# A change to a kernel

A Trainium2 kernel in raw Bass. Each change is traced through the code before it is run; then its result is given, and at the end why.

## The inputs

From the reference program:

~~~python
D_MODEL = 1024
BATCH = 1
SEQ = 256
DEPTH = 2
DEC_BATCH = 8
DEC_SEQ = 1
PAST_LEN = 2048
PAGE_SIZE = 128
D_A = D_MODEL // 2
H_A = 4
DK_A = D_A // H_A
DV_A = D_A // H_A
D_B = D_MODEL // 2
NB_B = 4
BS_B = D_B // NB_B
CONV_W = 4
RG_C = 8.0
H_C = 4
D_C = D_MODEL // 2
DK_C_TOT = D_MODEL // 4
DK_C = DK_C_TOT // H_C
DV_C = D_C // H_C
GATE_RANK = 16
GLA_TAU = 16.0
CHUNK = 64
FFN_DIM = 2816
N_SUB = 3
EPS = 1e-6
IN_SPLITS = (D_A, D_A, D_A, D_A, D_B, D_B, DK_C_TOT, DK_C_TOT, D_C, D_C, GATE_RANK, D_MODEL, D_MODEL, D_MODEL)
N_IN = sum(IN_SPLITS)
kernel_name = 'hybrid_hgrn2_rglru_gla_macaron_adaln_step'
_drawn_inputs = setup_inputs
def setup_inputs(seed: int = 0) -> dict:
    key = jax.random.key(seed)
    ks = iter(jax.random.split(key, 40))
    nrm = lambda shape, s: s * jax.random.normal(next(ks), shape, jnp.float32)
    a0 = jax.random.uniform(next(ks), (DEPTH, D_B), jnp.float32, minval=0.9, maxval=0.999)
    return {
        'x_prompt': nrm((BATCH, SEQ, D_MODEL), 1.0),
        'x_sample': nrm((DEC_BATCH, DEC_SEQ, D_MODEL), 1.0),
        'c_prompt': nrm((BATCH, D_MODEL), 1.0),
        'c_sample': nrm((DEC_BATCH, D_MODEL), 1.0),
        'state_hgrn': nrm((DEPTH, DEC_BATCH, H_A, DK_A, DV_A), 1.0),
        'state_conv': nrm((DEPTH, DEC_BATCH, CONV_W - 1, D_B), 1.0),
        'state_rglru': nrm((DEPTH, DEC_BATCH, D_B), 0.5),
        'state_gla': nrm((DEPTH, DEC_BATCH, H_C, DK_C, DV_C), 1.0),
        'w_ada': nrm((DEPTH, D_MODEL, N_SUB * 3 * D_MODEL), D_MODEL ** -0.5),
        'b_ada': nrm((DEPTH, N_SUB * 3 * D_MODEL), 0.02),
        'norm_gain': 1.0 + nrm((DEPTH, N_SUB, D_MODEL), 0.02),
        'w_ffn_in': nrm((DEPTH, 2, D_MODEL, 2 * FFN_DIM), D_MODEL ** -0.5),
        'w_ffn_out': nrm((DEPTH, 2, FFN_DIM, D_MODEL), FFN_DIM ** -0.5),
        'w_in': nrm((DEPTH, D_MODEL, N_IN), D_MODEL ** -0.5),
        'hgrn_lb_logits': nrm((DEPTH, D_A), 0.1),
        'hgrn_norm': 1.0 + nrm((DEPTH, DV_A), 0.02),
        'conv_w': nrm((DEPTH, CONV_W, D_B), CONV_W ** -0.5),
        'conv_b': nrm((DEPTH, D_B), 0.02),
        'rg_wa': nrm((DEPTH, NB_B, BS_B, BS_B), BS_B ** -0.5),
        'rg_ba': nrm((DEPTH, D_B), 0.02),
        'rg_wx': nrm((DEPTH, NB_B, BS_B, BS_B), BS_B ** -0.5),
        'rg_bx': nrm((DEPTH, D_B), 0.02),
        'rg_lambda': jnp.log(a0) - jnp.log1p(-a0),
        'gla_w_alpha': nrm((DEPTH, GATE_RANK, DK_C_TOT), GATE_RANK ** -0.5),
        'gla_b_alpha': nrm((DEPTH, DK_C_TOT), 0.02),
        'gla_norm': 1.0 + nrm((DEPTH, DV_C), 0.02),
        'w_br_a': nrm((DEPTH, D_A, D_MODEL), D_A ** -0.5),
        'w_br_b': nrm((DEPTH, D_B, D_MODEL), D_B ** -0.5),
        'w_br_c': nrm((DEPTH, D_C, D_MODEL), D_C ** -0.5),
        'w_out': nrm((DEPTH, D_MODEL, D_MODEL), D_MODEL ** -0.5),
        'final_norm': 1.0 + nrm((D_MODEL,), 0.02),
    }
def setup_inputs(seed=0):
    import zlib
    import numpy as np
    out = dict(_drawn_inputs(seed))
    spreads = {}
    factors = {'hgrn_norm': 4.955,
     'conv_b': 2.745,
     'rg_ba': 8.0,
     'rg_bx': 7.784,
     'gla_b_alpha': 4.283,
     'gla_norm': 5.151,
     'final_norm': 2.765}
    for name, (base, spread) in spreads.items():
        noise = np.random.default_rng([zlib.crc32(name.encode()), seed]).standard_normal(out[name].shape)
        drawn = base * np.exp(spread * noise) if base else spread * noise
        out[name] = __import__('jax').numpy.asarray(drawn.astype(out[name].dtype))
    for name, factor in factors.items():
        out[name] = (out[name] * factor).astype(out[name].dtype)
    return out
~~~

## The kernel

This version passes the check below. Parts that the changes do not touch are left out, as marked.

~~~python
import concourse.bass as bass
from concourse import mybir
from contextlib import ExitStack
F = mybir.dt.float32
FR = mybir.dt.float32r
I32 = mybir.dt.int32
ACT = mybir.ActivationFunctionType
ALU = mybir.AluOpType
P = 128
D = 1024
KT = D // P
T, NB = 256, 8
NT = T + NB
NL = 2
FFN = 2816
FT = FFN // P
H = 4
EPS = 1e-6
SLOTS, RAW, LOOK, UC = 4, 6, 3, 1024
WARM = 10
U_IN, U_OUT, U_MIX = 2 * FT, 3 * KT, 84
OUT_K = (8, 8, 6)
BASE = {}
_at = 0
for _name, _n in (("in0", U_IN), ("out0", U_OUT), ("mix", U_MIX), ("in1", U_IN), ("out1", U_OUT)):
    BASE[_name] = _at
    _at += _n
UNITS = _at
ADA_BLOCKS = [(0, 0), (0, 1)]
ADA_FIRST = {}
def plan_ada():
    for l in range(NL):
        for stage, places, blocks in (
                ("in0", (7, 17, 27, 37), [(l, 2), (l, 3)]),
                ("out0", (7, 15), [(l, 4)]),
                ("mix", (10, 22, 34, 46, 60, 70), [(l, 5), (l, 6), (l, 7)]),
                ("in1", (7, 17, 27, 37), [(l, 8), (l + 1, 0)]),
                ("out1", (7, 15), [(l + 1, 1)])):
            blocks = [b for b in blocks if b[0] < NL]
            for n, place in enumerate(places[:2 * len(blocks)]):
                ADA_FIRST[(l, stage, place)] = 8 * len(ADA_BLOCKS) + 4 * n
            ADA_BLOCKS.extend(blocks)
plan_ada()
def ada_done(l, stage, place):
    n = ADA_FIRST.get((l, stage, place))
    return None if n is None or n % 8 == 0 else n // 8
def load_order():
    out = [("a", n) for n in range(4)] + [("m", n) for n in range(LOOK)] + [("a", n) for n in range(4, 16)]
    for l in range(NL):
        for stage, count in (("in0", U_IN), ("out0", U_OUT), ("mix", U_MIX), ("in1", U_IN), ("out1", U_OUT)):
            for k in range(count):
                n = l * UNITS + BASE[stage] + k
                if n >= LOOK:
                    out.append(("m", n))
                if (l, stage, k) in ADA_FIRST:
                    out += [("a", ADA_FIRST[(l, stage, k)] + i) for i in range(4)]
    return out
LOADS = load_order()
LOAD_AT = {load: c for c, load in enumerate(LOADS)}
HEAD = dict(sq=0, ms=1, weigh=1, root=1, inverse=1, spread=2, scaled=2, high=3, low=3)
HEAD_AT = dict(A=59, C=67)
C_AQ, C_AF, C_AI, C_AG, C_BX, C_BG = 0, 512, 1024, 1536, 2048, 2560
C_CQ, C_CK, C_CV, C_CG, C_CA, C_MA, C_MB, C_MC = 3072, 3328, 3584, 4096, 4608, 4624, 5648, 6672
def mixer_units():
    out = []
    for kind, n in (("f", 4), ("q", 4), ("i", 4)):
        out += [("in", kind, j) for j in range(n)]
    out += [("ca", "ca", 0), ("ca", "ca", 1)]
    for kind, n in (("cq", 2), ("ck", 2), ("cv", 4), ("bx", 4), ("bg", 4)):
        out += [("in", kind, j) for j in range(n)]
    out += [("rg", "wa", 0), ("rg", "wx", 0)]
    for kind, n in (("cg", 4), ("ag", 4), ("ma", 8)):
        out += [("in", kind, j) for j in range(n)]
    for j in range(4):
        out += [("in", "mb", 2 * j), ("in", "mb", 2 * j + 1), ("br", "b", j)]
    out += [("in", "mc", j) for j in range(4)]
    out += [("br", "a", j) for j in range(4)]
    out += [("in", "mc", j) for j in range(4, 8)]
    out += [("br", "c", j) for j in range(4)]
    out += [("out", "o", j) for j in range(8)]
    return out
MIX = mixer_units()
assert len(MIX) == U_MIX
COLS = dict(f=C_AF, q=C_AQ, i=C_AI, cq=C_CQ, ck=C_CK, cv=C_CV, bx=C_BX, bg=C_BG, cg=C_CG, ag=C_AG,
            ma=C_MA, mb=C_MB, mc=C_MC)
BY_ACT = {"f", "bx", "bg", "wa", "wx", "ma", "mb", "mc"}
def mixer_groups():
    out = []
    for u, (kind, what, j) in enumerate(MIX):
        e = "A" if what in BY_ACT else "V"
        if kind in ("in", "out"):
            out.append((e, what, j, u))
        elif kind == "ca" and j == 1:
            out.append((e, what, 0, u))
        elif kind == "rg":
            out += [(e, what, n, u) for n in range(4)]
        elif kind == "br":
            out += [(e, "br" + what, 2 * j + n, u) for n in range(2)]
    return out
MG = mixer_groups()
GI = {(what, j): n for n, (_, what, j, _) in enumerate(MG)}
EV_IN, EV_OUT, EV_MIX = "AV" * FT, "V" * KT, "".join(g[0] for g in MG)
EV = EV_IN + EV_OUT + EV_MIX + EV_IN + EV_OUT
G_BASE = {"in0": 0, "out0": 2 * FT, "mix": 2 * FT + KT, "in1": 2 * FT + KT + len(MG),
          "out1": 4 * FT + KT + len(MG)}
EV_TOT = {e: EV.count(e) for e in "AV"}
def ev_count(e, g):
    return EV[:g].count(e)
SCRATCH = 4096
PC = dict(gain=0, convw=24, convb=40, rba=44, rbx=48, lam=52, glab=56, hnorm=58, gnorm=59, lb=60,
          fnorm=68, bada=76, L1=148, l1m=152, oml=156, nsp=160)
NPAR = 164
LEVELS = [0, 1, 2, 4, 8, 16, 32, 64, 128]
PE_LV = {"A": [16 + 4 * i for i in range(9)], "C": [25 + 3 * i for i in range(9)]}
BATCHES = [("A", 0), ("A", 1), ("A", 2), ("A", 3), ("C", 0), ("C", 1)]
def trunk(nc, x_prompt, x_sample, c_prompt, c_sample, state_hgrn, state_conv, state_rglru, state_gla,
          w_ada, b_ada, norm_gain, w_ffn_in, w_ffn_out, w_in, hgrn_lb_logits, hgrn_norm, conv_w,
          conv_b, rg_wa, rg_ba, rg_wx, rg_bx, rg_lambda, gla_w_alpha, gla_b_alpha, gla_norm, w_br_a,
          w_br_b, w_br_c, w_out, final_norm, y_p, y_s, hg_p, hg_s, cv_p, cv_s, rl_p, rl_s, gl_p, gl_s):
    ctx = ExitStack()
    with ctx:
        def sem(name):
            return ctx.enter_context(nc.semaphore(name))
        def sb(name, shape, dt=F, c=ctx):
            return c.enter_context(nc.sbuf_tensor(name, shape, dt))
        raw = sb("raw", [P, RAW, UC])
        whi = sb("whi", [P, SLOTS, UC], FR)
        wlo = sb("wlo", [P, SLOTS, UC], FR)
        x = sb("x", [P, KT, NT])
        hH = sb("hH", [P, KT, NT], FR)
        hL = sb("hL", [P, KT, NT], FR)
        tmp = sb("tmp", [P, KT, NT])
        mod = sb("mod", [P, 72, 9])
        Gs = sb("Gs", [P, KT, 9])
        gate = sb("gate", [P, KT, 9])
        par_all = sb("par_all", [P, NL, NPAR])
        cst = sb("cst", [P, KT, 32])
        ident = sb("ident", [P, P])
        ones = sb("ones", [P, T])
        mask = sb("mask", [P, 8, P])
        rstd = sb("rstd", [P, 1, NT])
        t8 = sb("t8", [P, KT, NB])
        epst = sb("epst", [P, 1])
        scrap = sb("scrap", [P, 1])
        adaT = sb("adaT", [P, 2 * P])
        onecol = sb("onecol", [P, 2 * H - 1])
        sc = {"A": sb("scA", [P, H, 384]), "C": sb("scC", [P, H, 384])}
        VTA = sb("VTA", [P, 2, 512])
        st = sb("st", [P, 2, NB, P])
        vblk1 = sb("vblk1", [40, NB * P])
        sTs = sb("sTs", [40, 2, 512])
        wal = sb("wal", [16, 256])
        tail = sb("tail", [P, 4, 20])
        cbuf = sb("cbuf", [P, 4, 32])
        fS = sb("fS", [P, 6, NB])
        with ExitStack() as c0:
            stage = sb("stage", [P, 2, D], c=c0)
            xc = sb("xc", [16, 2, D], c=c0)
            rows = sb("rows", [P, 4, P], c=c0)
            setup_t = sb("setup_t", [P, 8, 16], c=c0)
        with ExitStack() as c1:
            hidH = sb("hidH", [P, FT, NT], FR, c=c1)
            hidL = sb("hidL", [P, FT, NT], FR, c=c1)
            sil = sb("sil", [P, 2, NT], c=c1)
            hid = sb("hid", [P, 2, NT], c=c1)
        c2 = ctx.enter_context(ExitStack())
        yH = sb("yH", [P, 12, NT], FR, c=c2)
        yL = sb("yL", [P, 12, NT], FR, c=c2)
        B = {"A": sb("bA", [P, 4, NT], c=c2), "C": sb("bC", [P, 2, NT], c=c2)}
        Q = {"A": sb("qA", [P, 4, NT], c=c2), "C": sb("qC", [P, 2, NT], c=c2)}
        K = {"A": sb("kA", [P, 4, NT], c=c2), "C": sb("kC", [P, 2, NT], c=c2)}
        V = {"A": sb("vA", [P, 4, NT], c=c2), "C": sb("vC", [P, 4, NT], c=c2)}
        GT = {"A": sb("gA", [P, 4, NT], c=c2), "C": sb("gC", [P, 4, NT], c=c2)}
        ca = sb("ca", [16, NT], c=c2)
        XB = sb("XB", [P, 8, NT], c=c2)
        X = {"A": sb("xA", [P, 2, 4, NT], c=c2), "C": sb("xC", [P, 2, 2, NT], c=c2)}
        sg = sb("sg", [P, 2, NT], c=c2)
        flat = lambda t_: t_[:, :, :].rearrange("p k t -> p (k t)")
        O = {"A": Q["A"], "C": V["C"]}
        VT = {"A": VTA, "C": flat(V["A"])[:, 0:D].rearrange("p (t n) -> p t n", t=2)}
        KTT = flat(K["A"])[:, 0:D].rearrange("p (t n) -> p t n", t=2)
# ... lines 182 to 185 left out
        BK = [ctx.enter_context(nc.psum_tensor(f"bank{i}", [P, 512], F)) for i in range(8)]
        AUX = BK[4:]
# ... lines 188 to 192 left out
        PER = {}
        S = {}
        def event(name, per=1):
            S[name], PER[name] = sem(name), per
# ... lines 197 to 233 left out
        def wait(eng, name, L, i=0):
            eng.wait_ge(S[name], L * PER[name] + i + 1)
        def bc(ap, shape):
            return ap.broadcast_to(shape)
        def unit(L, stage, k):
            return L * UNITS + BASE[stage] + k
        def raw_of(kind, n):
            return LOAD_AT[(kind, n)] % RAW
        def has_landed(eng, kind, n):
            c = LOAD_AT[(kind, n)]
            eng.wait_ge(landed[c % RAW], (c // RAW + 1) * 16)
        def load(sp, kind, n, dst, src):
            c = LOAD_AT[(kind, n)]
            if c >= RAW:
                was, m = LOADS[c - RAW]
                if was == "m":
                    sp.wait_ge(lo_done, m + 1 + SLOTS)
                else:
                    sp.wait_ge(S["ada_used"], m + 1)
            sp.dma_start(dst, src).then_inc(landed[c % RAW], 16)
        def cols_of(n):
            n %= UNITS
            for stage in ("out0", "out1"):
                if BASE[stage] <= n < BASE[stage] + U_OUT:
                    return OUT_K[(n - BASE[stage]) % 3] * P
            if BASE["mix"] <= n < BASE["mix"] + U_MIX:
                return 512 if MIX[n - BASE["mix"]][0] in ("ca", "rg") else UC
            return UC
        def split_hi(act, n):
            if n >= NL * UNITS:
                return
            s, r, w = n % SLOTS, raw_of("m", n), cols_of(n)
            has_landed(act, "m", n)
            act.wait_ge(unit_done, n + 1)
            nc.scalar.activation(whi[:, s, 0:w], raw[:, r, 0:w], ACT.Copy).then_inc(hi_done, 1)
        def split_lo(dve, n):
            if n >= NL * UNITS:
                return
            s, r, w = n % SLOTS, raw_of("m", n), cols_of(n)
            dve.wait_ge(hi_done, n + 1)
            nc.vector.tensor_tensor(wlo[:, s, 0:w], raw[:, r, 0:w], whi[:, s, 0:w].bitcast(F),
                                    ALU.subtract).then_inc(lo_done, 1)
        def unit_ready(pe, n):
            pe.wait_ge(lo_done, n + 1 + SLOTS)
        def unit_used(eng, n):
            eng.wait_ge(unit_done, n + 1 + SLOTS)
        def before_stage(eng, L, stage):
            b = G_BASE[stage]
            for e in "AV":
                if L * EV_TOT[e] + ev_count(e, b):
                    eng.wait_ge(evac[e], L * EV_TOT[e] + ev_count(e, b))
        def group_done(eng, L, stage, g):
            g += G_BASE[stage]
            e = EV[g]
            eng.wait_ge(evac[e], L * EV_TOT[e] + ev_count(e, g + 1))
        def mm3(out, s, col, rh, rl, start, stop):
            a, b = whi[:, s, col:col + P], wlo[:, s, col:col + P]
            nc.tensor.matmul(out, a, rh, start=start, stop=False)
            nc.tensor.matmul(out, a, rl, start=False, stop=False)
            return nc.tensor.matmul(out, b, rh, start=False, stop=stop)
        def st_in_count(i):
            return 16 * (i // 2 + 1 + (1 if i >= 4 else 0))
        def evacuated(eng, L, what, j):
            group_done(eng, L, "mix", GI[(what, j)])
        def in_mix(b):
            return ADA_BLOCKS[b][1] in (5, 6, 7)
        def ada_bank(b):
            return BK[3] if in_mix(b) else AUX[b % 2]
        ADA_BEFORE = [max((p_ for p_ in range(b) if in_mix(p_) == in_mix(b) and (in_mix(b) or p_ % 2 == b % 2)),
                          default=None) for b in range(len(ADA_BLOCKS))]
        row_src = []
        for l in range(NL):
            row_src.append([
                (PC["gain"], norm_gain[l].rearrange("s (k p) -> (s k) p", p=P)),
                (PC["convw"], conv_w[l].rearrange("j (k p) -> (j k) p", p=P)),
                (PC["convb"], conv_b[l].rearrange("(k p) -> k p", p=P)),
                (PC["rba"], rg_ba[l].rearrange("(k p) -> k p", p=P)),
                (PC["rbx"], rg_bx[l].rearrange("(k p) -> k p", p=P)),
                (PC["lam"], rg_lambda[l].rearrange("(k p) -> k p", p=P)),
                (PC["glab"], gla_b_alpha[l].rearrange("(k p) -> k p", p=P)),
                (PC["hnorm"], hgrn_norm[l:l + 1, :]),
                (PC["gnorm"], gla_norm[l:l + 1, :]),
                (PC["lb"], hgrn_lb_logits.rearrange("l (k p) -> (l k) p", p=P)),
                (PC["fnorm"], final_norm.rearrange("(k p) -> k p", p=P)),
            ])
        N_ROWS = sum(len(r) for r in row_src) + NL
        block = ctx.enter_context(nc.Block())
        @block.sync
        def _(sp):
            r3 = lambda ap, k: ap.rearrange("p (k n) -> p k n", k=k)
            def ada_load(n):
                l, k = ADA_BLOCKS[n // 8]
                kt = n % 8
                load(sp, "a", n, raw[:, raw_of("a", n)], w_ada[l, kt * P:(kt + 1) * P, k * D:(k + 1) * D])
            def in_load(L, f, k):
                n = unit(L, f"in{f}", k)
                col = k // 2 * P + (k % 2) * FFN
                load(sp, "m", n, r3(raw[:, raw_of("m", n)], KT),
                     w_ffn_in[L, f, :, col:col + P].rearrange("(k p) n -> p k n", p=P))
            def out_load(L, f, k):
                n = unit(L, f"out{f}", k)
                t, part = k // 3, k % 3
                src = w_ffn_out[L, f, part * 8 * P:(part * 8 + OUT_K[part]) * P, t * P:(t + 1) * P]
                load(sp, "m", n, r3(raw[:, raw_of("m", n), 0:OUT_K[part] * P], OUT_K[part]),
                     src.rearrange("(k p) n -> p k n", p=P))
            def mix_load(L, u):
                kind, what, j = MIX[u]
                n = unit(L, "mix", u)
                s = raw_of("m", n)
                if kind == "in":
                    c = COLS[what] + j * P
                    dst, src = r3(raw[:, s], KT), w_in[L, :, c:c + P]
                elif kind == "ca":
                    dst, src = r3(raw[:, s, 0:512], 4), w_in[L, j * 512:(j + 1) * 512, C_CA:C_CA + P]
                elif kind == "rg":
                    w = rg_wa if what == "wa" else rg_wx
                    load(sp, "m", n, r3(raw[:, s, 0:512], 4), w[L].rearrange("n k j -> k n j"))
                    return
                elif kind == "br":
                    w = {"a": w_br_a, "b": w_br_b, "c": w_br_c}[what]
                    dst, src = r3(raw[:, s], 4), w[L, :, j * 256:(j + 1) * 256]
                else:
                    dst, src = r3(raw[:, s], KT), w_out[L, :, j * P:(j + 1) * P]
                load(sp, "m", n, dst, src.rearrange("(k p) n -> p k n", p=P))
            for kind, n in LOADS:
                if kind == "a":
                    ada_load(n)
                    continue
                L, k = n // UNITS, n % UNITS
                if k < BASE["out0"]:
                    in_load(L, 0, k)
                elif k < BASE["mix"]:
                    out_load(L, 0, k - BASE["out0"])
                elif k < BASE["in1"]:
                    mix_load(L, k - BASE["mix"])
                elif k < BASE["out1"]:
                    in_load(L, 1, k - BASE["in1"])
                else:
                    out_load(L, 1, k - BASE["out1"])
        @block.tensor
        def _(pe):
            mm, tr = nc.tensor.matmul, nc.tensor.transpose
            pe.sem_inc(unit_done, SLOTS)
            pe.wait_ge(set_pool, 2)
            pe.wait_ge(set_load[2], 48)
            for k in range(KT):
                last = tr(AUX[2][:, k * 9:k * 9 + 9], xc[0:9, 1, k * P:(k + 1) * P], ident[0:9, 0:9])
            last.then_inc(set_pe, 1)
            pe.wait_ge(set_load[1], 32)
            for t in range(2):
                for k in range(KT):
                    last = tr(BK[2 * t + k // 4][:, (k % 4) * P:(k % 4 + 1) * P],
                              stage[:, t, k * P:(k + 1) * P], ident[:, :])
            last.then_inc(set_pe, 1)
            for k in range(KT):
                last = tr(AUX[3][:, k * 8:k * 8 + 8], xc[0:8, 0, k * P:(k + 1) * P], ident[0:8, 0:8])
            last.then_inc(set_pe, 1)
            pe.wait_ge(set_dve, 1)
            def ada_units(n0, count):
                for n in range(n0, n0 + count):
                    b, kt = n // 8, n % 8
                    ps = ada_bank(b)
                    if kt == 0 and ADA_BEFORE[b] is not None:
                        wait(pe, "ada_turned", 0, ADA_BEFORE[b])
                    has_landed(pe, "a", n)
                    src = raw[:, raw_of("a", n), :].rearrange("p (b j i) -> p j b i", j=4, i=32)
                    for j in range(4):
                        last = mm(ps[32 * j:32 * j + 32, 0:256].rearrange("p (b i) -> p b i", i=32),
                                  cst[:, kt], src[:, j], start=(kt == 0), stop=(kt == KT - 1))
                    last.then_inc(S["ada_used"], 1)
            def ada_group(L, stage, k):
                n = ADA_FIRST.get((L, stage, k))
                if n is not None:
                    ada_units(n, 4)
            def add_squares(L, sub, k):
                wait(pe, "sq_ready", L, sub * KT + k)
                last = mm(AUX[3][:, 0:NT], ones[:, 0:P], tmp[:, k], start=(k == 0), stop=(k == KT - 1))
                if k == KT - 1:
                    last.then_inc(S["ms_done"], 1)
            def keep_warm(n):
                for _ in range(n):
                    mm(AUX[2][:, 0:T], ones[:, 0:P], ones[:, :], start=True, stop=True)
            def ffn(L, f):
                si, so = f"in{f}", f"out{f}"
                before_stage(pe, L, si)
                if f == 1:
                    wait(pe, "tail_evac", L)
                    wait(pe, "ada_turned", 0, ADA_BLOCKS.index((L, 7)))
                for k in range(U_IN):
                    n = unit(L, si, k)
                    unit_ready(pe, n)
                    if k >= 4:
                        group_done(pe, L, si, k - 4)
                    for kt in range(KT):
                        if k == 0 and kt % 2 == 0:
                            wait(pe, "h_lo", L, f * 8 + kt // 2)
                        last = mm3(BK[k % 4][:, 0:NT], n % SLOTS, kt * P, hH[:, kt], hL[:, kt], kt == 0, kt == KT - 1)
                    last.then_inc(unit_done, 1)
                    ada_group(L, si, k)
                for k in range(U_OUT):
                    n = unit(L, so, k)
                    t, part = k // 3, k % 3
                    unit_ready(pe, n)
                    if k < 3:
                        wait(pe, "hid_lo", L, f * FT + (7, 15, FT - 1)[k])
                    if part == 0:
                        group_done(pe, L, *((so, t - 4) if t >= 4 else (si, U_IN - 4 + t)))
                    for i in range(OUT_K[part]):
                        kt = part * 8 + i
                        last = mm3(BK[t % 4][:, 0:NT], n % SLOTS, i * P, hidH[:, kt], hidL[:, kt],
                                   kt == 0, kt == FT - 1)
                    last.then_inc(unit_done, 1)
                    if part == 1 and t >= 1:
                        add_squares(L, 2 * f + 1, t - 1)
                    ada_group(L, so, k)
                add_squares(L, 2 * f + 1, KT - 1)
                keep_warm(WARM)
            def level(L, br, li):
                m = LEVELS[li]
                base = 0 if br == "A" else 2
                if m:
                    wait(pe, br + "_mul", L, li - 1)
                if li:
                    wait(pe, br + "_sc", L, li - 1)
                for tile in range(2):
                    if m == 128 and tile == 1:
                        continue
                    for h in range(H):
                        if br == "A":
                            sel_ = lambda t_, h=h: t_[:, h]
                        else:
                            sel_ = lambda t_, h=h: t_[64 * (h % 2):64 * (h % 2) + 64, h // 2]
                        if m == 0:
                            k_, q_ = sel_(K[br]), sel_(Q[br])
                        else:
                            k_ = q_ = sel_(X[br][:, li % 2])
                        s0 = tile * P
                        t0 = P if m == 128 else tile * P
                        bank, col = (tile, h * P) if br == "A" else (h % 2, (h // 2 * 2 + tile) * P)
                        out, q_ = AUX[base + bank][:, col:col + P], q_[:, t0:t0 + P]
                        if 0 < m < P:
                            out, q_ = (v_.rearrange("p (n two m) -> p n two m", two=2, m=m)[:, :, 1]
                                       for v_ in (out, q_))
                        last = mm(out, k_[:, s0:s0 + P], q_, start=True, stop=True)
                last.then_inc(S[br + "_mm"], 1)
            def values_T(L, br):
                base = 0 if br == "A" else 2
                for t in range(2):
                    for h in range(H):
                        last = tr(AUX[base + t][:, h * P:(h + 1) * P], V[br][:, h, t * P:(t + 1) * P], ident[:, :])
                last.then_inc(S[br + "_vT"], 1)
            def sample_T(L, n):
                src = (K["A"], V["A"], K["C"], V["C"])[n]
                if n >= 1:
                    wait(pe, "sTe", L, n - 1)
                for h in range(2 if n == 2 else 4):
                    last = tr(AUX[3][0:NB, h * P:(h + 1) * P], src[:, h, T:NT], ident[:, :])
                last.then_inc(S["sT"], 1)
            def outputs(L, br):
                wait(pe, br + "_sc", L, 8)
                wait(pe, br + "_vTe", L)
                for h in range(H):
                    o = AUX[h // 2][:, (h % 2) * T:(h % 2 + 1) * T]
                    v0, v1 = (VT[br][:, t, h * P:(h + 1) * P] for t in range(2))
                    mm(o, v0, sc[br][:, h, 0:T], start=True, stop=False)
                    last = mm(o[:, P:T], v1, sc[br][:, h, T:T + P], start=False, stop=True)
                last.then_inc(S[br + "_o"], 1)
            def kend_T(L, br):
                wait(pe, br + "_kend", L)
                for t in range(2):
                    for h in range(4 if br == "A" else 2):
                        last = tr(AUX[2 + t][:, h * P:(h + 1) * P], X[br][:, 1, h, t * P:(t + 1) * P], ident[:, :])
                last.then_inc(S[br + "_kT"], 1)
            def final_state(L, br):
                wait(pe, br + "_kTe", L)
                dk = P if br == "A" else 64
                for h in range(H):
                    for t in range(2):
                        last = mm(AUX[2][0:dk, h * P:(h + 1) * P], KTT[:, t, h * dk:(h + 1) * dk],
                                  VT[br][:, t, h * P:(h + 1) * P], start=(t == 0), stop=(t == 1))
                last.then_inc(S[br + "_S"], 1)
            def sample_kv(L, i):
                br, j = BATCHES[i]
                wait(pe, "sTe", L, 3)
                if i == 0:
                    wait(pe, "A_oe", L)
                if i == 4:
                    wait(pe, "C_oe", L)
                if i not in (0, 4):
# ... lines 523 to 536 left out
            def sample_o(L, i):
# ... lines 538 to 544 left out
                for e in range(1 if br == "A" else 2):
                    for b in range(NB):
                        if br == "A":
                            w, q_, h = st[:, i % 2, b], Q["A"][:, j, T + b:T + b + 1], j
                        else:
                            r = slice(64 * e, 64 * e + 64)
                            w, q_, h = st[r, i % 2, b], Q["C"][r, j, T + b:T + b + 1], 2 * j + e
                        bank = 3 if br == "A" or e == 0 else 2
                        last = mm(AUX[bank][:, h * NB + b:h * NB + b + 1], w, q_, start=True, stop=True)
                last.then_inc(S["so"], 1)
            def head_ms(L, br):
                wait(pe, br + "_sq", L)
                wait(pe, br + "_Se", L)
                for h in range(H):
                    last = mm(AUX[0][0:H, 0:NT], onecol[:, H - 1 - h:2 * H - 1 - h], X["A"][:, 0, h],
                              start=(h == 0), stop=(h == H - 1))
                last.then_inc(S[br + "_ms"], 1)
            def head_spread(L, br):
                wait(pe, br + "_rec", L)
                for h in range(H):
                    last = mm(AUX[h][:, 0:NT], bc(ident[0:H, h:h + 1], [H, P]), X["A"][0:H, 1, 0], start=True, stop=True)
                last.then_inc(S[br + "_spread"], 1)
            def mixer(L):
                g = [0]
                def take_bank():
                    if g[0] == 0:
                        before_stage(pe, L, "mix")
                    if g[0] >= 3:
                        group_done(pe, L, "mix", g[0] - 3)
                    g[0] += 1
                    return BK[(g[0] - 1) % 3][:, 0:NT]
                pe.wait_ge(rows_in, (L + 1) * 32)
                for j in range(4):
                    tr(AUX[0][:, j * 32:j * 32 + 24], crow[:, j * P:(j + 1) * P], ident[0:24, 0:24])
                    last = tr(AUX[0][:, j * 32 + 24:j * 32 + 32], hrow[:, j * P:(j + 1) * P], ident[0:8, 0:8])
                last.then_inc(S["rowsT"], 1)
                for u, (kind, what, j) in enumerate(MIX):
                    n = unit(L, "mix", u)
                    s = n % SLOTS
                    unit_ready(pe, n)
# ... lines 585 to 681 left out
                    if u == 75:
# ... lines 683 to 685 left out
                        last.then_inc(S["tailT"], 1)
                    ada_group(L, "mix", u)
                add_squares(L, 2, KT - 2)
                add_squares(L, 2, KT - 1)
                keep_warm(WARM)
            ada_units(0, 4)
            pe.wait_ge(set_load[0], 16 * N_ROWS)
            for j in range(NL):
                tr(AUX[2][:, 80 + j * 76:80 + (j + 1) * 76], rows[0:76, j, :], ident[0:76, 0:76])
            for j in range(NL):
                last = tr(AUX[2][:, 240 + j * 72:240 + (j + 1) * 72], rows[0:72, 2 + j, :], ident[0:72, 0:72])
            last.then_inc(set_pe, 1)
            ada_units(4, 4)
            pe.wait_ge(set_pool, 3)
            for k in range(KT):
                add_squares(0, 0, k)
            ada_units(8, 8)
            pe.wait_ge(set_dve, 2)
            keep_warm(WARM)
            for L in range(NL):
                ffn(L, 0)
                mixer(L)
# ... lines 708 to 717 left out
        def level_views(br, li):
            m = LEVELS[li]
            r = lambda t_: t_.rearrange("p h (n two m) -> p h n two m", two=2, m=m)
            b = r(B[br][:, :, 0:T])
            e = r(X[br][:, li % 2, :, 0:T])
            shape = [P, 4 if br == "A" else 2, T // (2 * m), m]
            ref = bc(b[:, :, :, 0, m - 1:m], shape)
            return m, r, b, e, ref
        @block.gpsimd
        def _(pool):
# ... lines 728 to 745 left out
            def pm_(ins):
                ins.then_inc(set_mask, 1)
                n_mask[0] += 1
                pool.wait_ge(set_mask, n_mask[0])
# ... lines 750 to 756 left out
            def args(L, br, li):
                m, r, b, e, ref = level_views(br, li)
                if li >= 3:
                    wait(pool, br + "_mm", L, li - 2)
                g.tensor_tensor(e[:, :, :, 1], b[:, :, :, 1], ref, ALU.subtract)
                g.tensor_tensor(e[:, :, :, 0], ref, b[:, :, :, 0], ALU.subtract).then_inc(S[br + "_arg"], 1)
            def kend_args(L, br):
                wait(pool, br + "_mm", L, 7)
                n = 4 if br == "A" else 2
                g.tensor_tensor(X[br][:, 1, :, 0:T], bc(B[br][:, :, T - 1:T], [P, n, T]), B[br][:, :, 0:T],
                                ALU.subtract).then_inc(S[br + "_kearg"], 1)
            def st_load(L, i):
                br, j = BATCHES[i]
                if i >= 2:
                    wait(pool, "so", L, i - 2)
                    pool.wait_ge(st_out[i % 2], L * 48 + (i // 2) * 16)
                if br == "A":
                    src = state_hgrn[L:L + 1, :, j].rearrange("o b d v -> d (o b) v")
                    g.dma_start(st[:, i % 2], src).then_inc(st_in[i % 2], 16)
                else:
                    src = state_gla[L:L + 1, :, 2 * j:2 * j + 2].rearrange("o b e d v -> e d (o b) v")
                    for e in range(2):
                        g.dma_start(st[64 * e:64 * e + 64, i % 2], src[e]).then_inc(st_in[i % 2], 16)
            def st_store(L, i):
                br, j = BATCHES[i]
                wait(pool, "st_new", L, i)
                if br == "A":
                    dst = hg_s[L:L + 1, :, j].rearrange("o b d v -> d (o b) v")
                else:
                    dst = gl_s[L:L + 1, :, 2 * j:2 * j + 2].rearrange("o b e d v -> (e d) (o b) v")
                g.dma_start(dst, st[:, i % 2]).then_inc(st_out[i % 2], 16)
            def v_blocks(L, n):
                r0, h = (0, n) if n < 4 else (32, n - 4)
                if n == 0:
                    wait(pool, "sTe", L, 3)
                    wait(pool, "A_kearg", L)
                if n >= 2:
                    wait(pool, "kv", L, {2: 0, 3: 1, 4: 2, 5: 3, 6: 4, 7: 4}[n])
                g.tensor_tensor(vblk[n % 2][r0:r0 + NB].rearrange("p (b v) -> p b v", b=NB),
                                bc(sTs[r0:r0 + NB, 1:2, h * P:(h + 1) * P], [NB, NB, P]),
                                bc(ident[r0:r0 + NB, r0:r0 + NB].rearrange("p (b o) -> p b o", o=1), [NB, NB, P]),
                                ALU.mult).then_inc(S["vblk"], 1)
            def mixer(L):
# ... lines 800 to 808 left out
                wait(pool, "A_cum", L)
                order = sorted([(p, br, li) for br in "AC" for li, p in enumerate(PE_LV[br]) if li])
                for n, (p, br, li) in enumerate(order):
                    if br == "C" and li == 1:
                        wait(pool, "C_cum", L)
# ... lines 814 to 837 left out
                g.dma_start(rl_s[lx].rearrange("o b d -> (o b) d"), crow[12:20, 0:512]).then_inc(stored, 16)
            for L in range(NL):
                mixer(L)
            for i in range(2):
                pool.wait_ge(st_out[i], NL * 48)
            pool.wait_ge(fin_out, NL * 32)
            pool.wait_ge(stored, NL * 64)
            pool.wait_ge(direct, NL * 16)
        @block.scalar
        def _(act):
            def a(out, in_, func, **k):
                return nc.scalar.activation(out, in_, func, **k)
            act.dma_start(xc[0:1, 1, :], c_prompt).then_inc(set_load[2], 16)
            act.dma_start(xc[1:9, 1, :], c_sample).then_inc(set_load[2], 16)
            act.dma_start(xc[0:8, 0, :], x_sample[:, 0, :]).then_inc(set_load[2], 16)
            for t in range(2):
                act.dma_start(stage[:, t, :], x_prompt[0, t * P:(t + 1) * P, :]).then_inc(set_load[1], 16)
            for l in range(NL):
                for row, src in row_src[l]:
                    act.dma_start(rows[row:row + src.shape[0], l, :], src).then_inc(set_load[0], 16)
# ... lines 858 to 872 left out
            def A_(ins):
                ins.then_inc(act_seq, 1)
                seq[0] += 1
            def own(L):
                act.wait_ge(act_seq, seq[0])
            def square(L, i):
                wait(act, "x_ready", L, i)
                a(tmp[:, i % KT], x[:, i % KT], ACT.Square).then_inc(S["sq_ready"], 1)
            def load_sqrt(L):
                a(scrap[:, :], epst[:, :], ACT.Sqrt)
            def root(L, sub):
                wait(act, "ms_done", L, sub)
                a(rstd[:, 0], AUX[3][:, 0:NT], ACT.Sqrt, bias=epst[:, 0:1], scale=1.0 / D)\
                    .then_inc(S["root_done"], 1)
            def apply_norm(L, sub):
                def high(p_):
                    wait(act, "h_p", L, sub * 4 + p_)
                    if p_ == 0:
                        wait(act, "h_s", L, sub)
                    a(hH[:, 2 * p_:2 * p_ + 2], tmp[:, 2 * p_:2 * p_ + 2], ACT.Copy).then_inc(S["h_hi"], 1)
# ... lines 893 to 903 left out
            def ffn(L, f):
# ... lines 905 to 908 left out
                a(scrap[:, :], epst[:, :], ACT.Silu)
                for k in range(U_IN):
                    n, pair = unit(L, si, k), k // 2
                    if k % 2 == 0:
                        unit_used(act, n)
                        a(sil[:, pair % 2], BK[k % 4][:, 0:NT], ACT.Silu).then_inc(evac["A"], 1)
                        split_hi(act, n + LOOK)
                    else:
                        split_hi(act, n + LOOK)
                        group_done(act, L, si, k)
                        a(hidH[:, pair], hid[:, pair % 2], ACT.Copy).then_inc(S["hid_hi"], 1)
                load_sqrt(L)
                for k in range(U_OUT):
                    split_hi(act, unit(L, so, k) + LOOK)
                    if k % 3 == 0 and k:
                        square(L, (2 * f + 1) * KT + k // 3 - 1)
                square(L, (2 * f + 1) * KT + KT - 1)
                if (L, f) != (NL - 1, 1):
                    l, sub = (L, 1) if f == 0 else (L + 1, 0)
                    root(l, sub)
                    apply_norm(l, sub)
            def mixer(L):
                z, x0, x1, kk = B["A"], X["A"][:, 0], X["A"][:, 1], K["A"]
                EVAC = {
# ... lines 933 to 938 left out
                for u, (kind, what, j) in enumerate(MIX):
                    n_unit = unit(L, "mix", u)
                    split_hi(act, n_unit + LOOK)
                    for n, (e, w, t, ug) in enumerate(MG):
                        if ug != u or e != "A":
                            continue
                        if w in ("wa", "wx"):
# ... lines 946 to 1032 left out
                    O_SCALE = {"A": 0.5, "C": 1.0}
# ... lines 1034 to 1082 left out
                apply_norm(L, 2)
            for k in range(LOOK):
                split_hi(act, k)
            root(0, 0)
            apply_norm(0, 0)
            for L in range(NL):
                ffn(L, 0)
                mixer(L)
                ffn(L, 1)
            act.sem_inc(fin_act, 1)
            wait(act, "ms_done", NL, 0)
            a(rstd[:, 0], AUX[3][:, 0:NT], ACT.Sqrt, bias=epst[:, 0:1], scale=1.0 / D).then_inc(fin_act, 1)
            act.wait_ge(fin_pe, 1)
            for t in range(2):
                for half in range(2):
                    last = a(stage[:, t, half * 512:(half + 1) * 512], BK[2 * t + half][:, :], ACT.Copy)
                last.then_inc(fin_act, 1)
                act.wait_ge(fin_act, 3 + t)
                act.dma_start(y_p[0, t * P:(t + 1) * P, :], stage[:, t, :]).then_inc(y_out, 16)
            act.wait_ge(fin_dve, 2)
            act.dma_start(y_s[:, 0, :], xc[0:NB, 0, :]).then_inc(y_out, 16)
            act.wait_ge(y_out, 48)
        @block.vector
        def _(dve):
# ... lines 1107 to 1109 left out
            def neg_abs(out, in_):
                return v.scalar_tensor_tensor(out, in_, -1.0, in_, ALU.mult, ALU.min)
            dve.sem_inc(lo_done, SLOTS)
            n0 = [0]
            def st_(ins):
                ins.then_inc(dve_set, 1)
                n0[0] += 1
                dve.wait_ge(dve_set, n0[0])
# ... lines 1118 to 1136 left out
            s4 = lambda k: setup_t[:, k, 0:4]
            s8 = lambda k: setup_t[:, k:k + NL, 0:4]
            logits = par_all[:, 0, PC["lb"]:PC["lb"] + 4 * NL].rearrange("p (l n) -> p l n", l=NL)
            st_(tt(s4(2), logits[:, 0], logits[:, 1], ALU.max))
            st_(tt(s8(0), logits, bc(setup_t[:, 2:3, 0:4], [P, NL, 4]), ALU.subtract))
            st_(neg_abs(s8(4), both("lam")))
            dve.sem_inc(set_dve, 1)
            dve.wait_ge(set_act, 2)
            st_(tt(s4(2), s4(0), s4(1), ALU.add))
            st_(v.reciprocal(s4(2), s4(2)))
            st_(tt(s8(0), s8(0), bc(setup_t[:, 2:3, 0:4], [P, NL, 4]), ALU.mult))
            st_(tt(s4(3), s4(0), s4(1), ALU.add))
            st_(tt(s4(1), s4(3), s4(0), ALU.subtract))
# ... lines 1150 to 1167 left out
            def V_(ins):
                ins.then_inc(dve_seq, 1)
                seq[0] += 1
            def own(L):
                dve.wait_ge(dve_seq, seq[0])
            def to_mod(b):
                wait(dve, "ada_used", 0, 8 * b + 7)
                if b:
                    wait(dve, "mod_ready", 0, b - 1)
                v.transpose(adaT[:, :], ada_bank(b)[:, 0:256]).then_inc(S["ada_turned"], 1)
                wait(dve, "ada_turned", 0, b)
                l, k = ADA_BLOCKS[b]
                c0_ = PC["bada"] + 8 * k
                tt(mod[:, 8 * k:8 * k + 8], adaT[:, :].rearrange("p (t r) -> p t r", r=32)[:, :, 0:9],
                   bc(par_all[:, l, c0_:c0_ + 8].rearrange("p (t o) -> p t o", o=1), [P, 8, 9]), ALU.add)\
                    .then_inc(S["mod_ready"], 1)
            def ada_ends(L, stage, place):
                b = ada_done(L, stage, place)
                if b is None:
                    return
                to_mod(b)
                l, k = ADA_BLOCKS[b]
                wait(dve, "mod_ready", 0, b)
                if k % 3 == 1:
                    gains(l, k // 3)
                if k % 3 == 2:
                    gates(l, k // 3)
            def gains(L, sub):
                gain = par_all[:, L, PC["gain"] + sub * 8:PC["gain"] + sub * 8 + 8].rearrange("p (k o) -> p k o", o=1)
                v.scalar_tensor_tensor(Gs[:, :, :], mod[:, sub * 24 + 8:sub * 24 + 16, :], 1.0,
                                       bc(gain, [P, KT, 9]), ALU.add, ALU.mult).then_inc(S["G_ready"], 1)
            def gates(L, sub):
                V_(v.tensor_single_scalar(gate[:, :, :], mod[:, sub * 24 + 16:sub * 24 + 24, :], 0.5, ALU.mult))
            def scale_samples(L, sub):
                own(L)
                wait(dve, "G_ready", L, sub)
                V_(tt(tmp[:, :, T:NT], tmp[:, :, T:NT], Gs[:, :, 1:9], ALU.mult))
                own(L)
                tt(tmp[:, :, T:NT], tmp[:, :, T:NT], mod[:, sub * 24:sub * 24 + 8, 1:9], ALU.add)\
                    .then_inc(S["h_s"], 1)
            def normed(L, sub, samples=True):
                wait(dve, "root_done", L, sub)
                V_(v.reciprocal(rstd[:, 0], rstd[:, 0]))
                own(L)
                V_(tt(tmp[:, :, T:NT], x[:, :, T:NT], bc(rstd[:, :, T:NT], [P, KT, NB]), ALU.mult))
                for p_ in range(4):
                    k = slice(2 * p_, 2 * p_ + 2)
                    tt(tmp[:, k, 0:T], x[:, k, 0:T], bc(rstd[:, :, 0:T], [P, 2, T]), ALU.mult)\
                        .then_inc(S["xn_ready"], 1)
                    if p_ == 0 and samples:
                        scale_samples(L, sub)
            def low(L, sub):
                for p_ in range(4):
                    k = slice(2 * p_, 2 * p_ + 2)
                    wait(dve, "h_hi", L, sub * 4 + p_)
                    tt(hL[:, k], tmp[:, k], hH[:, k].bitcast(F), ALU.subtract).then_inc(S["h_lo"], 1)
            def add_tile(L, ps, t):
                V_(tt(t8[:, t], ps[:, T:NT], gate[:, t, 1:9], ALU.mult))
                v.scalar_tensor_tensor(x[:, t, 0:T], ps[:, 0:T], gate[:, t, 0:1], x[:, t, 0:T], ALU.mult, ALU.add)\
                    .then_inc(evac["V"], 1)
                own(L)
                tt(x[:, t, T:NT], x[:, t, T:NT], t8[:, t], ALU.add).then_inc(S["x_ready"], 1)
            def ffn(L, f):
                si, so = f"in{f}", f"out{f}"
                if f == 1:
                    dve.wait_ge(stored, (L + 1) * 64)
                    dve.wait_ge(fin_out, (L + 1) * 32)
                for k in range(U_IN):
                    n, pair = unit(L, si, k), k // 2
                    split_lo(dve, n + LOOK)
                    if k % 2 == 1:
                        unit_used(dve, n)
# ... lines 1240 to 1245 left out
                own(L)
                for k in range(U_OUT):
                    n = unit(L, so, k)
                    split_lo(dve, n + LOOK)
                    if k % 3 == 2:
                        unit_used(dve, n)
                        add_tile(L, BK[k // 3 % 4], k // 3)
                    ada_ends(L, so, k - 2)
                if (L, f) != (NL - 1, 1):
                    l, sub = (L, 1) if f == 0 else (L + 1, 0)
                    normed(l, sub)
                    low(l, sub)
            def mixer(L):
# ... lines 1259 to 1262 left out
                def conv_tiles(lo_, hi_):
                    for d in range(1, 4):
                        own(L)
                        for j in range(lo_, hi_):
                            w = pcol("convw", (3 - d) * 4 + j)
                            V_(v.scalar_tensor_tensor(cv[:, j, d:T], bx[:, j, 0:T - d], w, cv[:, j, d:T],
                                                      ALU.mult, ALU.add))
                            buf = cbuf[:, j, 0:24].rearrange("p (b i) -> p b i", i=3)[:, :, 3 - d]
                            V_(v.scalar_tensor_tensor(cv[:, j, T:NT], buf, w, cv[:, j, T:NT],
                                                      ALU.mult, ALU.add))
                def multiply(br, li):
                    m, r, b, e, ref = level_views(br, li)
                    wait(dve, br + "_exp", L, li - 1)
                    tt(e[:, :, :, 1], e[:, :, :, 1], r(Q[br][:, :, 0:T])[:, :, :, 1], ALU.mult)
                    tt(e[:, :, :, 0], e[:, :, :, 0], r(K[br][:, :, 0:T])[:, :, :, 0], ALU.mult)\
                        .then_inc(S[br + "_mul"], 1)
                def keep(br, li):
                    m = LEVELS[li]
                    wait(dve, br + "_mm", L, li)
                    if br == "C":
# ... lines 1283 to 1291 left out
                        last.then_inc(S["C_sc"], 1)
                        return
                    ps = lambda t: AUX[t][:, :].rearrange("p (h t) -> p h t", h=4)
                    if m == 128:
# ... lines 1296 to 1300 left out
                    last.then_inc(S[br + "_sc"], 1)
                for u, (kind, what, j) in enumerate(MIX):
                    n_unit = unit(L, "mix", u)
                    split_lo(dve, n_unit + LOOK)
                    for n, (e, w, t, ug) in enumerate(MG):
                        if ug != u or e != "V":
                            continue
                        unit_used(dve, n_unit)
# ... lines 1309 to 1354 left out
                    if u == 8:
                        wait(dve, "A_k", L)
                        for h in range(H):
                            last = v.tensor_scalar(kk[:, h], kk[:, h], pcol("oml", h), None, ALU.mult)
                            V_(ts(x1[:, h], x0[:, h], pcol("l1m", h), pcol("L1", h), ALU.add, ALU.subtract))
                            V_(ts(z[:, h], x0[:, h], pcol("l1m", h), pcol("L1", h), ALU.add, ALU.max))
# ... lines 1361 to 1374 left out
                    if u == 15:
                        wait(dve, "C_alpha", L)
                        for jj in range(2):
                            V_(v.tensor_scalar(zc[:, jj, 0:T], AUX[2][:, jj * 256:jj * 256 + 256],
                                               pcol("glab", jj), None, ALU.add))
                            last = v.tensor_scalar(zc[:, jj, T:NT], AUX[3][:, jj * 8:jj * 8 + 8],
                                                   pcol("glab", jj), None, ALU.add)
                        last.then_inc(S["C_z"], 1)
                        wait(dve, "C_z", L)
# ... lines 1384 to 1391 left out
                    if u == 18:
# ... lines 1393 to 1397 left out
                        last.then_inc(S["C_cum"], 1)
                    for n, uu in enumerate((16, 17, 19, 23)):
                        if u == uu:
                            wait(dve, "sT", L, n)
# ... lines 1402 to 1467 left out
                    if u == 62:
# ... lines 1469 to 1471 left out
                        last.then_inc(S["C_kTe"], 1)
                    for i, uu in enumerate((54, 55, 56, 57, 64, 65)):
                        if u == uu:
                            wait(dve, "kv", L, i)
# ... lines 1476 to 1507 left out
                    if u == 76:
                        wait(dve, "tailT", L)
                        v.tensor_copy(crow[0:20, 0:512], AUX[0][0:20, :]).then_inc(S["tail_evac"], 1)
                    ada_ends(L, "mix", u - 2)
                own(L)
                normed(L, 2)
                low(L, 2)
            for k in range(LOOK):
                split_lo(dve, k)
            normed(0, 0, samples=False)
# ... lines 1518 to 1522 left out
            low(0, 0)
            for L in range(NL):
                ffn(L, 0)
                mixer(L)
# ... lines 1527 to 1536 left out
_INS = ['x_prompt', 'x_sample', 'c_prompt', 'c_sample', 'state_hgrn', 'state_conv', 'state_rglru', 'state_gla',
# ... lines 1538 to 1540 left out
_OUTS = [(1, T, D), (NB, 1, D), (NL, 1, 4, 128, 128), (NL, NB, 4, 128, 128), (NL, 1, 3, 512), (NL, NB, 3, 512),
         (NL, 1, 512), (NL, NB, 512), (NL, 1, 4, 64, 128), (NL, NB, 4, 64, 128)]
def kernel(**inputs):
    import numpy as _np
# ... lines 1545 to 1548 left out
    for name in _INS:
        a = _np.ascontiguousarray(inputs[name])
        arrays[f"in_{name}"] = a
        args.append(nc.dram_tensor(f"in_{name}", a.shape, mybir.dt.from_np(a.dtype), kind="ExternalInput").ap())
    for i, shape in enumerate(_OUTS):
        args.append(nc.dram_tensor(f"out_{i}", shape, F, kind="ExternalOutput").ap())
    trunk(nc, *args)
    r = _run(nc, [arrays], core_ids=[0])
    return tuple(r.results[0][f"out_{i}"] for i in range(len(_OUTS)))
~~~

## The check

Each version is built for the chip and then run in the instruction-level simulator with its race detector on. The run must end, and the outputs must be finite and agree with the reference within bounds. A version can fail by a data race, a semaphore race, a deadlock, NaN or inf, wrong values, a read of memory that it has not written, or a refusal by the build. The simulator fills memory that was never written with NaN and refuses most reads of bytes that still belong to an earlier tile. The race detector takes semaphore waits and drains, with what follows from them, as order. Queue order serves between TensorE's matmuls and transposes, except in the row-tile case below; on another engine it does not order a compute instruction's write after an earlier compute instruction's read, whatever the distance. It also counts as data races, when nothing orders them, two engines on one PSUM bank and 32-partition quadrant, reads included; two matmuls from different row tiles of one tiling mode into one bank and quadrant; and two Pool instructions in which different Q7 cores both read or both write the same 16 partitions, the cores being counted from each operand's start partition. A wait on an engine's compute instruction covers its earlier compute instructions. Most reads of SBUF or PSUM bytes last written under another tensor's name are refused, padding included.

## Change 1, to the kernel above

~~~diff
--- before.py
+++ after.py
@@ -26,34 +26,34 @@
     BASE[_name] = _at
     _at += _n
 UNITS = _at
+def unit_at(l, stage, k):
+    return l * UNITS + BASE[stage] + k
 ADA_BLOCKS = [(0, 0), (0, 1)]
 ADA_FIRST = {}
 def plan_ada():
     for l in range(NL):
         for stage, places, blocks in (
-                ("in0", (7, 17, 27, 37), [(l, 2), (l, 3)]),
-                ("out0", (7, 15), [(l, 4)]),
-                ("mix", (10, 22, 34, 46, 60, 70), [(l, 5), (l, 6), (l, 7)]),
-                ("in1", (7, 17, 27, 37), [(l, 8), (l + 1, 0)]),
-                ("out1", (7, 15), [(l + 1, 1)])):
+                ("in0", (12, 32), [(l, 2), (l, 3)]),
+                ("out0", (11,), [(l, 4)]),
+                ("mix", (16, 40, 66), [(l, 5), (l, 6), (l, 7)]),
+                ("in1", (12, 32), [(l, 8), (l + 1, 0)]),
+                ("out1", (11,), [(l + 1, 1)])):
             blocks = [b for b in blocks if b[0] < NL]
-            for n, place in enumerate(places[:2 * len(blocks)]):
-                ADA_FIRST[(l, stage, place)] = 8 * len(ADA_BLOCKS) + 4 * n
+            for n, place in enumerate(places[:len(blocks)]):
+                ADA_FIRST[(l, stage, place)] = 8 * len(ADA_BLOCKS) + 8 * n
             ADA_BLOCKS.extend(blocks)
 plan_ada()
 def ada_done(l, stage, place):
     n = ADA_FIRST.get((l, stage, place))
-    return None if n is None or n % 8 == 0 else n // 8
+    return None if n is None else n // 8
 def load_order():
+    groups = {unit_at(l, stage, place) + LOOK: n for (l, stage, place), n in ADA_FIRST.items()}
     out = [("a", n) for n in range(4)] + [("m", n) for n in range(LOOK)] + [("a", n) for n in range(4, 16)]
-    for l in range(NL):
-        for stage, count in (("in0", U_IN), ("out0", U_OUT), ("mix", U_MIX), ("in1", U_IN), ("out1", U_OUT)):
-            for k in range(count):
-                n = l * UNITS + BASE[stage] + k
-                if n >= LOOK:
-                    out.append(("m", n))
-                if (l, stage, k) in ADA_FIRST:
-                    out += [("a", ADA_FIRST[(l, stage, k)] + i) for i in range(4)]
+    for n in range(NL * UNITS):
+        if n >= LOOK:
+            out.append(("m", n))
+        if n in groups:
+            out += [("a", groups[n] + i) for i in range(8)]
     return out
 LOADS = load_order()
 LOAD_AT = {load: c for c, load in enumerate(LOADS)}
@@ -404,7 +404,7 @@
             def ada_group(L, stage, k):
                 n = ADA_FIRST.get((L, stage, k))
                 if n is not None:
-                    ada_units(n, 4)
+                    ada_units(n, 8)
             def add_squares(L, sub, k):
                 wait(pe, "sq_ready", L, sub * KT + k)
                 last = mm(AUX[3][:, 0:NT], ones[:, 0:P], tmp[:, k], start=(k == 0), stop=(k == KT - 1))
~~~

### Trace

1. The diff in order.
 - `unit_at` is added: a pure index.
 - `plan_ada`: half-block groups of 4 ada loads become whole-block groups of 8. Places are now in0/in1 (12, 32), out0/out1 (11), mix (16, 40, 66).
 - `ada_done` returns n // 8 for every place.
 - `load_order`: a group's loads follow `("m", p + LOOK)` instead of `("m", p)`. This touches the `raw` slots, `landed`, and the waits on `lo_done` and `ada_used` in `load`.
 - `ada_group` calls `ada_units(n, 8)`. This touches banks AUX[0], AUX[1] and BK[3], plus `ada_used` and `ada_turned`.

2. Numbering. `ADA_BLOCKS` starts with 2 entries, so in0 gives (0,0,12)->16 and (0,0,32)->24. Then out0 11->32, and mix 16->40, 40->48, 66->56. Then in1 12->64, 32->72, and out1 11->80. Layer 1: in0 88 and 96, out0 104, mix 112, 120 and 128. For in1 the filter leaves [(1,8)], so only place 12->136. For out1 the list is empty, so there is no place. The total is 18 blocks and 144 loads. Each is 0..15 from the prefix or in exactly one group, with no gap. The setup still uses `ada_units(0, 4)`, `(4, 4)`, `(8, 8)`, which matches the prefix.

3. Does every m load still occur once? The loop runs n over `NL * UNITS` with `n >= LOOK`, and the prefix holds 0..2. The keys p+3 all lie inside the range; the last is in1's place 12 of layer 1. PE consumes the groups in increasing n, as does `LOADS`, so `sp.wait_ge(S["ada_used"], m + 1)` stays consistent with the increments.

4. Ring of 6, first group, p = 12, with `LOADS` reading ... m12 m13 m14 m15 a16..a23 m16. The load six back must be consumed:
 - a16 needs m10, a17 m11, a18 m12, a19 m13, a20 m14, a21 m15, a22 a16, a23 a17.
 - m16 needs a18, m17 a19, up to m21 needing a23.
 The new demand is that a21 needs `lo_done` of m15. That split is issued in iteration 12 of ACT and DVE. ACT's `split_hi` waits `unit_done >= 16`, which is SLOTS 4 plus 12 units, so units 0..11 suffice. In iteration 12 (even) ACT first does `unit_used(act, n)` for unit 12, which PE finishes before its ada group. DVE does `split_lo` first. The loads a22 and a23 need only a16 and a17 used by PE, and these have landed. No cycle.

5. Can PE be stuck in the group while DVE stands in `to_mod`? The printed out and mix loops call `ada_ends(L, ..., k - 2)` after the split. At out0, p = 11, DVE waits `ada_used` 8b+7 in iteration 13. By then iteration 11 has issued the split of p+3 = 14, the last one the group's loads need. ACT iterations 9 and 10 include `square` for tile 2, whose x comes from DVE iteration 8, before the group. Closed by iteration 11's `split_lo(dve, n + LOOK)` standing two iterations ahead of that `to_mod`.

6. The in loop's `ada_ends` call is in the left-out lines 1240 to 1245. The old completing places were 17 and 37, reached at odd k; the new ones, 12 and 32, are reached at even k = 14 and 34. Would the call be skipped if it sat under `if k % 2 == 1`? Those lines cannot be seen. Both printed siblings put the call at loop level, outside their own `if`; this cannot be closed further and stays as a residual risk.

7. Mixer, p = 16, 40, 66. PE after unit p now needs ACT and DVE to have finished iteration p-1 and begun p. Formerly a3 of a group needed only m(p-2). A cycle would need ACT or DVE at iteration <= p-1 to wait for something PE issues after unit p.
 - p = 16: DVE at 15 waits `C_alpha`. The ca group closes with unit 13, and the PE line that issues the product is left out. DVE's `sT` wait at 16 comes after that iteration's split.
 - p = 40: `PE_LV` puts A level 6 and C level 5 on unit 40 itself. `keep` for them needs their matmuls, which precede `ada_group` in the unit body. Earlier levels sit at 36 and 37.
 - p = 66: DVE waits kv 5 at iteration 65, and the PE place of `sample_kv(L, 5)` is left out. Head C starts at 67, afterwards.
 In the other direction, the split of p+4 (iteration p+1) needs a(n+2) used. PE in unit p, before its group, would have to wait on iteration p+1 to close a cycle. The old order made m(p+3), iteration p, need the group's first load used, so its limit was stricter at its own places. The printed lines show no such wait; the full schedule is partly hidden.

8. Banks and order of turning. `ADA_BEFORE` gives 2->0, 3->1, 4->2, 8->4, 9->3, 10->8, 11->9, 12->10, 13->11, 17->13, and 5->none, 6->5, 7->6, 14->7, 15->14, 16->15. Each predecessor that has a place is turned by DVE two iterations after it. For example, block 5 turns at 18 before block 6 starts at 40, and block 2 turns at 14 before block 4 in out0. No wait reaches forward.

9. PSUM conflict at stage edges? Block 4 is in AUX[0], turned in out0 iteration 13. The mixer's row transposes write AUX[0] after `add_squares(L, 1, 7)`, whose `sq_ready` follows DVE's tile 7 at iteration 23, after the turn. Block 5 in BK[3] starts after unit 16, and `before_stage(pe, L, "mix")` on the first bank covers the old readers of BK[3]. Block 7 is turned at 68, and ffn 1 waits `ada_turned` for (L, 7). AUX[0] or AUX[1] in in1 starts at unit 12, later than the former 7, behind `tail_evac`.

10. Accumulation. `start=(kt == 0)` opens a block and `kt == KT - 1` ends it. The eight steps are now contiguous, and the four j outputs lie in separate 32-partition quadrants. By the Trainium skill's PSUM page, the first matmul clears its bank only on the quadrants it writes. Nothing shares them.

11. Are `mod`, `gate` and `Gs` ready before use and not overwritten early?
 - (l,2) gives `gates` at in0 iteration 14, if the call stands there, before the first out0 `add_tile`. The readers of the old gate were add tiles of the previous stage, behind the later waits of `normed` and `low` on ACT's work.
 - (l,4) gives `gains` at out0 iteration 13, before `normed`. Old `Gs` readers finished before `h_hi`, which DVE awaited.
 - (l,5) gives the gate at mix 18. Its readers come from unit 76 and the out0 readers are finished, again through `low`.
 - (l,7) gives `gains` at 68, before `normed(L, 2)`. (l,8) gives the gate at in1 14, before out1. (l+1,1) gives `gains` at out1 13.
 `adaT` reuse is held by `wait(dve, "mod_ready", 0, b - 1)`. RAW into `gates` is held by the wait on `mod_ready` b.

12. Semaphores on `landed`. Load c on a slot is issued only after load c-6 was consumed, and its consumer had waited for the full 16. The Trainium skill's DMA page warns against two DMAs in flight on one semaphore; here at most one is in flight per slot.

13. Weighing. Numbering and ring order close on printed lines; bank turns and modulation timing do so but for left-out lines such as the in loop's `ada_ends` call. The riskiest new access is a group's sixth load, which reuses the slot of m(p+3) while PE stands after unit p. It is closed by `split_lo` and `split_hi` of p+3 being issued in iteration p, where `unit_done` is awaited for no unit after p. What remains is a possible deadlock through the hidden in-loop call or hidden mixer places. The forecast is a pass.

Verdict before the run: it passes the check (chance of passing: 86 in 100).

### Result

The version passed the check. It also gave the right result on a Trainium2 chip.

## Why change 1 passed

A near version deadlocked:

~~~text
DeadlockException: Deadlock detected!
simulate(): machine quiescent with 48 timeline(s) still parked — deadlock:
  core 0 I-14278: parked on SemWait { wait: SyncWait { sync_type: semaphore, id: 125, ant_name: Some("x_ready"), wait_mode: sem_ge_imm, wait_value: Some(16), wait_reg: None }, receive_overhead_ns: 8 }
  core 0 I-14833: parked on SemWait { wait: SyncWait { sync_type: semaphore, id: 100, ant_name: Some("landed0"), wait_mode: sem_ge_imm, wait_value: Some(272), wait_reg: None }, receive_overhead_ns: 4 }
[cut]
~~~

From that version to this one:

~~~diff
--- before.py
+++ after.py
@@ -27,4 +27,6 @@
     _at += _n
 UNITS = _at
+def unit_at(l, stage, k):
+    return l * UNITS + BASE[stage] + k
 ADA_BLOCKS = [(0, 0), (0, 1)]
 ADA_FIRST = {}
@@ -46,13 +48,11 @@
     return None if n is None else n // 8
 def load_order():
+    groups = {unit_at(l, stage, place) + LOOK: n for (l, stage, place), n in ADA_FIRST.items()}
     out = [("a", n) for n in range(4)] + [("m", n) for n in range(LOOK)] + [("a", n) for n in range(4, 16)]
-    for l in range(NL):
-        for stage, count in (("in0", U_IN), ("out0", U_OUT), ("mix", U_MIX), ("in1", U_IN), ("out1", U_OUT)):
-            for k in range(count):
-                n = l * UNITS + BASE[stage] + k
-                if n >= LOOK:
-                    out.append(("m", n))
-                if (l, stage, k) in ADA_FIRST:
-                    out += [("a", ADA_FIRST[(l, stage, k)] + i) for i in range(8)]
+    for n in range(NL * UNITS):
+        if n >= LOOK:
+            out.append(("m", n))
+        if n in groups:
+            out += [("a", groups[n] + i) for i in range(8)]
     return out
 LOADS = load_order()
~~~

The risk is a ring slot that must be reused before PE consumes the group. `split_hi(act, unit(L, so, k) + LOOK)` runs three units ahead, and `load` waits for the load six back.

In the near version the eight ada loads followed `("m", p)`. For out0 place 11, m55 is load 87, a32..a39 are 88..95 and m56 is 96. Load 96 uses slot 0 and awaits 17 * 16 = 272, which is the message's `landed0`. It needs load 90, a34, used, and PE uses a34 only after unit 55. ACT waits for m56 in out0 iteration 9, ahead of `square` for tile 2. PE in k = 10 waits for that square in `add_squares`, so it never reaches unit 55. The cycle closes. The parked `x_ready` 16, the last out0 tile, is likely a victim; its instruction is not named.

The key `unit_at(l, stage, place) + LOOK` moves the group behind m58. Now m56 is load 88 and needs only m50. The first split that needs the group is m59, behind a34, in iteration 12. The square needed at k = 10 comes earlier, and PE reaches the group after unit 55.

The rule comes from the code's waits; the message confirms it. In the kernel before the change, groups of four left m(p+1) waiting only for m(p-1).

The trace in hindsight. The forecast was right. Step 4 decided it, with a correct six-back count for the new order, and step 7 stated the right criterion: PE must not wait, before its group, on iteration p+1. Neither applied it to out0's `add_squares`, where the near version broke.

Step 5 is false in "ACT iterations 9 and 10 include square for tile 2": `k % 3 == 0` allows it only in iteration 9, after that iteration's split.

Step 6 rested on left-out lines, and step 7 partly on hidden mixer places. The result settles both: the in-stage call is reached at even places, and no mixer wait closes a cycle.

To carry over. When loads are regrouped in a shared ring that is split ahead of use, find for each load the one that frees its slot, then check that the consumer can reach that use without a result that the splitting engine produces after its wait, here `square` behind `split_hi`.
